# A change to a kernel

A Trainium2 kernel in raw Bass. Each change is traced through the code before it is run; then its result is given, and at the end why.

## The inputs

From the reference program:

~~~python
D_MODEL = 1024
BATCH = 1
SEQ = 1024
DEPTH = 1
CHUNK = 64
Q_BLOCK = 128
MIX_WIDTH = D_MODEL
MLA_HEADS = 4
QK_NOPE_DIM = 128
QK_ROPE_DIM = 64
V_HEAD_DIM = 128
Q_LORA_RANK = 256
KV_LORA_RANK = 128
MLA_WIDTH = MLA_HEADS * V_HEAD_DIM
POOL_WIDTH = MIX_WIDTH - MLA_WIDTH
POOL_WINDOWS = (2, 4, 8, 16)
POOL_GROUPS = len(POOL_WINDOWS)
POOL_GROUP_DIM = POOL_WIDTH // POOL_GROUPS
IN_COLS = Q_LORA_RANK + KV_LORA_RANK + QK_ROPE_DIM + POOL_WIDTH
D_FF = ((8 * D_MODEL + 3 * 256 - 1) // (3 * 256)) * 256
ROPE_THETA = 10000.0
EPS = 1e-6
SM_SCALE = (QK_NOPE_DIM + QK_ROPE_DIM) ** -0.5
N_MOD = 6
kernel_name = "hybrid_mla_pool_adaln_block"
_drawn_inputs = setup_inputs
def setup_inputs(seed: int = 0) -> dict:
    key = jax.random.key(seed)
    ks = jax.random.split(key, 24)
    f32 = jnp.float32
    nrm = lambda k, shape, s: jax.random.normal(k, shape, f32) * s
    gain = lambda k, shape: 1.0 + 0.05 * jax.random.normal(k, shape, f32)
    x = jax.random.normal(ks[0], (BATCH, SEQ, D_MODEL), f32)
    c = jax.random.normal(ks[1], (BATCH, D_MODEL), f32)
    offset = jax.random.randint(ks[2], (BATCH, 1), 0, 8192, dtype=jnp.int32)
    positions = offset + jnp.arange(SEQ, dtype=jnp.int32)[None, :]
    return {
        "x": x,
        "c": c,
        "positions": positions,
        "w_ada": nrm(ks[3], (DEPTH, D_MODEL, N_MOD * D_MODEL), 0.5 * D_MODEL ** -0.5),
        "b_ada": nrm(ks[4], (DEPTH, N_MOD * D_MODEL), 0.02),
        "g_mix": gain(ks[5], (DEPTH, D_MODEL)),
        "w_in": nrm(ks[6], (DEPTH, D_MODEL, IN_COLS), D_MODEL ** -0.5),
        "g_q": gain(ks[7], (DEPTH, Q_LORA_RANK)),
        "g_kv": gain(ks[8], (DEPTH, KV_LORA_RANK)),
        "w_uq": nrm(ks[9], (DEPTH, Q_LORA_RANK, MLA_HEADS, QK_NOPE_DIM + QK_ROPE_DIM), Q_LORA_RANK ** -0.5),
        "w_uk": nrm(ks[10], (DEPTH, KV_LORA_RANK, MLA_HEADS, QK_NOPE_DIM), KV_LORA_RANK ** -0.5),
        "w_uv": nrm(ks[11], (DEPTH, KV_LORA_RANK, MLA_HEADS, V_HEAD_DIM), KV_LORA_RANK ** -0.5),
        "w_pool": nrm(ks[12], (DEPTH, POOL_GROUPS, POOL_GROUP_DIM, POOL_GROUP_DIM), POOL_GROUP_DIM ** -0.5),
        "pool_scale": gain(ks[13], (DEPTH, POOL_WIDTH)),
        "w_o": nrm(ks[14], (DEPTH, MIX_WIDTH, D_MODEL), MIX_WIDTH ** -0.5),
        "g_ffn": gain(ks[15], (DEPTH, D_MODEL)),
        "w_gate": nrm(ks[16], (DEPTH, D_MODEL, D_FF), D_MODEL ** -0.5),
        "w_up": nrm(ks[17], (DEPTH, D_MODEL, D_FF), D_MODEL ** -0.5),
        "w_down": nrm(ks[18], (DEPTH, D_FF, D_MODEL), D_FF ** -0.5),
        "g_final": gain(ks[19], (D_MODEL,)),
    }
def setup_inputs(seed=0):
    import zlib
    import numpy as np
    out = dict(_drawn_inputs(seed))
    spreads = {}
    factors = {'g_mix': 5.294,
     'g_q': 8.0,
     'g_kv': 8.0,
     'w_uk': 2.846,
     'pool_scale': 5.703,
     'g_ffn': 3.862}
    for name, (base, spread) in spreads.items():
        noise = np.random.default_rng([zlib.crc32(name.encode()), seed]).standard_normal(out[name].shape)
        drawn = base * np.exp(spread * noise) if base else spread * noise
        out[name] = __import__('jax').numpy.asarray(drawn.astype(out[name].dtype))
    for name, factor in factors.items():
        out[name] = (out[name] * factor).astype(out[name].dtype)
    return out
~~~

## The kernel

This version passes the check below. Parts that the changes do not touch are left out, as marked.

~~~python
from contextlib import ExitStack
import numpy as np
import concourse.bass as bass
from concourse import mybir
ALU = mybir.AluOpType
ACT = mybir.ActivationFunctionType
AX = mybir.AxisListType
F32 = mybir.dt.float32
F32R = mybir.dt.float32r
BF16 = mybir.dt.bfloat16
I32 = mybir.dt.int32
P = 128
SEQ = 1024
D = 1024
KT = D // P
NT = SEQ // P
HALF = 512
HEADS = 4
NOPE = 128
ROPE = 64
RH = ROPE // 2
QR = 256
LAT = 128
VD = 128
TM = QR + LAT + ROPE
TMW = TM + ROPE
# ... lines 27 to 31 left out
NC = FT // 2
HK = KT // 2
EPS = 1e-6
SCALE = float((NOPE + ROPE) ** -0.5)
MASKED = -float(2.0 ** 100)
HI, LO = 0, 1
# ... lines 38 to 40 left out
N_ROWS = 48 + 8 + 8 + 4
ROW_MIX, ROW_FFN, ROW_POOL = 48, 56, 64
# ... lines 43 to 51 left out
def hybrid_block(nc, x, c, positions, w_ada, b_ada, g_mix, w_in, g_q, g_kv, w_uq, w_uk, w_uv,
# ... lines 53 to 57 left out
    def at(name, kb, shape, dt=F32):
        return nc.alloc_sbuf_tensor_at(name, shape, dt, offset=base + int(kb * KB))
    def sem(name):
        return enter(nc.semaphore(name))
    X = at("X", 0, [P, NT, D])
# ... lines 63 to 69 left out
    WP = at("WP", 24.5, [P, 2, GROUPS, P], F32R)
# ... lines 71 to 77 stand in the diff
    QS = at("QS", 64, [P, HEADS, SEQ], F32R)
    WTM = at("WTM", 96, [P, 2, KT, TM], F32R)
    WTMraw = at("WTMraw", 110, [P, KT, TM])
# ... lines 81 to 83 left out
    WUVraw = at("WUVraw", 122, [P, HEADS, VD])
    WU = at("WU", 124, [P, 2, 2, KT, P], F32R)
    WUraw = at("WUraw", 124, [P, 2, 2, KT, P])
    ADAS = at("ADAS", 124, [P, 4, 4, HALF])
# ... lines 88 to 94 left out
    TMO = at("TMO", 156, [P, NT, TMW])
    JUNK = at("JUNK", 188, [P, SEQ])
    ACC = at("ACC", 172, [P, 2, HALF])
# ... lines 98 to 102 left out
    GQ = at("GQ", 194, [P, QR])
    GKV = at("GKV", 195, [P, LAT])
    ROWS = at("ROWS", 195.5, [P, P])
    ANG = at("ANG", 176, [P, NT, RH])
# ... lines 107 to 113 stand in the diff
    WO0raw = at("WO0raw", 140, [P, KT, HALF])
# ... lines 115 to 122 left out
    JUNK2 = at("JUNK2", 180, [P, SEQ])
# ... lines 124 to 153 left out
    IDENT = at("IDENT", 196, [P, P])
    ONES = at("ONES", 196.5, [P, P])
# ... lines 156 to 158 left out
    def small(name, n, dt=F32):
        nonlocal o
        t = at(name, o, [P, n], dt)
        o += (4 * n + 31) // 32 * 32 / KB
        return t
# ... lines 164 to 169 stand in the diff
    POSI = small("POSI", NT, I32)
    POSF = small("POSF", NT)
    FREQ = small("FREQ", RH)
    INV = small("INV", 16)
    SS = small("SS", 16)
    VAR = small("VAR", 16)
    RS = small("RS", 16)
# ... lines 177 to 179 left out
    NEGM = small("NEGM", 32)
    SUM = small("SUM", 32)
# ... lines 182 to 185 left out
    SS4 = small("SS4", 4)
    RS3 = small("RS3", NT)
    assert o <= 199.8
    GT1 = at("GT1", 199.8125, [P, D])
    GT2 = at("GT2", 203.8125, [P, D])
# ... lines 191 to 197 stand in the diff
        qr_done qr_raw qr_rot qr_dup qr_T qr_hi qr_lo qn_done qn_hi qn_lo ql_done ql_hi ql_lo
# ... lines 199 to 201 left out
        tw_in tw_sum tw_out a11_out a22_out s_out a12_out""".split()
# ... lines 203 to 209 stand in the diff
    wu_in = [sem(f"wu_in{i}") for i in range(2)]
    wo_in = [sem(f"wo_in{i}") for i in range(4)]
    B = {}
    def counted_on(name, of, so_far):
        S[name], B[name] = S[of], so_far
    counted_on("d_hi", "lt_hi", NT)
    counted_on("d_ready", "lt_lo", NT)
# ... lines 217 to 229 stand in the diff
    counted_on("w12next_hi", "wuv_hi", 1)
    counted_on("w12next_ready", "wp_ready", 1)
    counted_on("xd_in", "wtm1", 16)
# ... lines 233 to 239 stand in the diff
    win_d = w_in.rearrange("l (k p) n -> p (l k) n", p=P)
# ... lines 241 to 244 left out
    hs_d = nc.dram_tensor("h_scratch", (7, NC, P, HALF), F32, kind="Internal").ap()
# ... lines 246 to 258 stand in the diff
        return ap.rearrange("p a b -> p (a b)")
    def tok(t):
        return slice(t * P, (t + 1) * P)
    def half(i):
        return slice(i * HALF, (i + 1) * HALF)
# ... lines 264 to 270 left out
    GORDER = list(range(GROUPS - 1, -1, -1))
# ... lines 272 to 314 left out
    @block.sync
# ... lines 316 to 348 stand in the diff
        sp.dma_start(GKV[:], g_kv.rearrange("l n -> (l n)").partition_broadcast(P)).then_inc(S["gkv_in"], 16)
        sp.wait_ge(S["gt_zero"], 1)
        sp.dma_start(GT1[0:1, :], b_ada[:, 2 * D:3 * D]).then_inc(S["gt_in"], 16)
# ... lines 352 to 370 stand in the diff
        sp.dma_start(WUQraw[:], wuq_d).then_inc(S["wuq_in"], 16)
        sp.dma_start(WUKraw[:], w_uk.rearrange("l c h d -> c (l h) d")).then_inc(S["wuk_in"], 16)
        sp.wait_ge(S["ql_done"], 8)
        for i in range(4):
            sp.dma_start(WO0raw[:, 2 * i:2 * i + 2, :], wo_d[:, 2 * i:2 * i + 2, half(0)]).then_inc(wo_in[i], 16)
        for q in range(N_MOD):
            if q >= 4:
                sp.wait_ge(S["mod_step"], B["mod_step"] + q - 3)
            ch, t = 6 + q // KT, q % KT
            sp.dma_start(MODRING[q % 4][:], ada_d[:, t, ch * HALF:(ch + 1) * HALF]).then_inc(mod_in[q % 4], 16)
        for n_, tiles in ((4, (7, 6, 3, 2)), (NT, (5, 4))):
# ... lines 382 to 385 left out
        for k in WO1_ORDER:
            sp.dma_start(WOraw[1][k], wo_d[:, k, half(1)]).then_inc(wo_in[k % 4], 16)
# ... lines 388 to 442 left out
        for n in range(NC):
            last = n == NC - 1
# ... lines 445 to 522 left out
    def _(pool):
        steps = 0
        def then(ins):
            nonlocal steps
            steps += 1
            ins.then_inc(S["pool_step"], 1)
            pool.wait_ge(S["pool_step"], steps)
        then(pool.memset(IDENT[:], 0.0))
        then(pool.affine_select(out=IDENT[:], in_=IDENT[:], compare_op=ALU.not_equal, fill=1.0, base=0,
                                pattern=[[-1, P]], channel_multiplier=1))
# ... lines 533 to 538 left out
        pool.memset(ONES[:], 1.0).then_inc(S["pool_const"], 1)
        pool.memset(GT1[:], 0.0).then_inc(S["gt_zero"], 1)
        for i in range(4):
# ... lines 542 to 556 stand in the diff
        for table, trig in ((0, COS), (1, SIN)):
# ... lines 558 to 560 left out
        both = TMO[:, :, QR + LAT:TMW].rearrange("p t (c a d) -> p t c a d", c=2, a=2)
        def twice(ap):
            return ap.rearrange("p t (o d) -> p t o d", o=1).broadcast_to([P, NT, 2, RH])
# ... lines 564 to 570 stand in the diff
        pool.tensor_scalar(flat(WP[:, HI]), flat(WPraw[:]), 1.0, 0.0, ALU.mult, ALU.add).then_inc(S["wp_hi"], 1)
        pool.wait_ge(S["wuv_in"], 16)
        pool.tensor_scalar(flat(WUV[:, HI]), flat(WUVraw[:]), 1.0, 0.0, ALU.mult, ALU.add).then_inc(S["wuv_hi"], 1)
# ... lines 574 to 602 left out
        for q in range(N_MOD):
            ch, t = divmod(q, KT)
# ... lines 605 to 668 left out
        for pair in range(1, NC):
# ... lines 670 to 676 left out
        def gated_in(j, part, c_, t):
            then(pool.tensor_tensor(part[:, j, :], part[:, j, :], GT2[:, half(c_)], ALU.mult))
            pool.tensor_tensor(XD[t][:, half(c_)], XD[t][:, half(c_)], part[:, j, :], ALU.add).then_inc(S["xd_part"], 1)
        pool.wait_ge(S["gt_ready"], 4)
# ... lines 681 to 691 left out
        for j in range(4):
            pool.wait_ge(S["ss3"], B["ss3"] + 4 + j + 1)
            pool.tensor_tensor(XD[4 + j][:, half(1)], XD[4 + j][:, half(1)], GT1[:, half(1)], ALU.mult).then_inc(S["xd_gain"], 1)
    @block.scalar
# ... lines 696 to 736 stand in the diff
                act.wait_ge(S["u_done"], 2 * i + hf + 1)
                act.activation(U[:, g, PADW + hf * HALF:PADW + (hf + 1) * HALF], PS[:, hf, :], ACT.Copy).then_inc(S["u_out"], 1)
        def lt_hi(t):
            act.wait_ge(S["lt_T"], t + 1)
            b = 2 + t % 4
            act.activation(LT[:, :, HI, tok(t)], PS[:, b, 0:3 * P].rearrange("p (k n) -> p k n", k=3), ACT.Copy)
            act.activation(KRT[:, HI, tok(t)], PS[:, b, 3 * P:], ACT.Copy).then_inc(S["lt_hi"], 1)
        def pooled_hi(i):
            g = GORDER[i]
            act.wait_ge(S["pooled"], i + 1)
# ... lines 747 to 752 stand in the diff
# ... lines 753 to 756 left out
        act.activation(WUQ[:, HI].rearrange("p k h d -> p (k h d)"), WUQraw[:].rearrange("p k h d -> p (k h d)"),
                       ACT.Copy).then_inc(S["wuq_hi"], 1)
        u_out(3)
        act.wait_ge(S["wukT"], 1)
        act.activation(WUK[:, HI].rearrange("p h c -> p (h c)"), PS[:, 6, :], ACT.Copy).then_inc(S["wuk_hi"], 1)
        for i, t in enumerate(BLOCKS):
            act.wait_ge(S["qr_done"], i + 1)
            act.activation(QRAW[:, t].rearrange("p h d -> p (h d)"), PS[:, 2 + i % 2, 0:HEADS * ROPE], ACT.Copy).then_inc(S["qr_raw"], 1)
            if i % 2 == 1:
                pooled_hi(i // 2)
        def pm_y(m):
            g, hf = GORDER[m // 2], m % 2
            act.wait_ge(S["pm_done"], m + 1)
            act.activation(HTf[:, 4 + g, half(hf)], PS[:, m % 2, :], ACT.Copy,
                           scale=COLS[:, ROW_POOL + g:ROW_POOL + g + 1]).then_inc(S["pm_y"], 1)
        def ql_hi(i):
            hf, h = 1 - i // 4, i % 4
# ... lines 774 to 794 left out
        def softmax_exp(n_, b, h):
# ... lines 796 to 800 left out
            act.activation(PR[:, h, 0:(b + 1) * P], flat(PS[:, sl:sl + 2, :])[:, 0:(b + 1) * P], ACT.Exp,
                           scale=SCALE, bias=NEGM[:, m:m + 1], accum_out=SUM[:, m:m + 1]).then_inc(S["exp_done"], 1)
# ... lines 803 to 824 left out
        def pm_hi(i):
            g, hf = GORDER[i // 2], i % 2
# ... lines 827 to 861 left out
        def modulate2(t):
            act.wait_ge(S["t2"], t + 1)
            act.wait_ge(S["modcols"], 2)
            for k in range(KT):
                bank = 4 + 2 * (t % 2) + k // 4
                out_ = HBf[:, k // HK, 2, k % HK, tok(t)] if t < 4 else HTf[:, k, tok(t)]
                last = act.activation(out_, PS[:, bank, (k % 4) * P:(k % 4 + 1) * P], ACT.Identity,
                                      scale=G2[:, k:k + 1], bias=MOD[:, 16 + k:17 + k])
# ... lines 870 to 966 left out
        for n in range(1, NC):
            last = n == NC - 1
# ... lines 969 to 1021 left out
        for j in range(4):
            act.wait_ge(S["xd_part"], B["xd_part"] + 8 + j + 1)
            act.wait_ge(S["ss3"], B["ss3"] + 4 + j)
            squares3(XD[4 + j][:, half(1)], HALF, SS4[:, j:j + 1])
        for j in range(4):
            act.wait_ge(S["xd_rest"], B["xd_rest"] + 4 + j + 1)
            act.wait_ge(S["ss3"], B["ss3"] + 8 + j)
# ... lines 1029 to 1031 left out
            act.activation(XD[4 + j][:, half(1)], XD[4 + j][:, half(1)], ACT.Copy, scale=RS3[:, 4 + j:5 + j]).then_inc(S["fin_act"], 1)
    @block.vector
    def _(dve):
        steps = 0
        def then(ins):
            nonlocal steps
            steps += 1
            ins.then_inc(S["dve_step"], 1)
            dve.wait_ge(S["dve_step"], steps)
        def inverse_root(res, ss, cols, width, done):
# ... lines 1042 to 1048 stand in the diff
            then(dve.tensor_scalar(r.bitcast(I32), ri, -1.0, RSQRT_MAGIC, ALU.mult, ALU.add))
            for step in range(3):
                if cols == 1:
                    then(dve.tensor_scalar(rt, r, r, VHALF[:], ALU.mult, ALU.mult))
                else:
                    then(dve.tensor_tensor(rt, r, r, ALU.mult))
                    then(dve.scalar_tensor_tensor(rt, rt, -0.5, v, ALU.mult, ALU.mult))
                ins = dve.scalar_tensor_tensor(r, rt, 1.5, r, ALU.add, ALU.mult)
                if step < 2:
                    then(ins)
            ins.then_inc(done, 1)
        def accumulate(j):
            buf, s, v = ada_piece(j)
            o_, kh = divmod(j, 2)
            ch = DVE_CHUNKS[o_]
            dve.wait_ge(s, v)
            gate_sum = ch in (4, 5, 10, 11)
            if gate_sum:
                dve.wait_ge(S["gt_in"], 16 if ch < 6 else 32)
                acc = (GT1 if ch < 6 else GT2)[:, half(ch % 2)]
            else:
                acc = ACC[:, ch % 2]
                if kh == 0 and o_ >= 2:
                    dve.wait_ge(S["colsum"], o_ - 1)
            for t in range(4):
                cs = CS[:, 4 * kh + t:4 * kh + t + 1]
                if not gate_sum and kh == 0 and t == 0:
                    ins = dve.tensor_scalar(acc, buf[:, t, :], cs, None, ALU.mult)
                else:
                    ins = dve.scalar_tensor_tensor(acc, buf[:, t, :], cs, acc, ALU.mult, ALU.add)
                if t < 3:
                    then(ins)
            ins.then_inc(S["acc_done"], 1)
            dve.wait_ge(S["acc_done"], j + 1)
        def xn1(t):
# ... lines 1084 to 1091 stand in the diff
        for t in range(NT):
            ins = dve.tensor_scalar(ANG[:, t, :], FREQ[:], POSF[:, t:t + 1], None, ALU.mult)
        then(ins)
        for turns in (4096.0, 1.0):
            then(dve.tensor_scalar(TURN[:], ANG[:], float(1 / (2 * np.pi * turns)), ROUND_MAGIC, ALU.mult, ALU.add))
            then(dve.tensor_scalar(TURN[:], TURN[:], -ROUND_MAGIC, None, ALU.add))
            for part in two_pi_parts():
# ... lines 1099 to 1134 stand in the diff
        def gate(n_):
            dve.wait_ge(S["colsum"], (3, 4, 9, 10)[n_])
# ... lines 1137 to 1145 stand in the diff
        then(dve.tensor_tensor(SIN[:], SQUART[:], SQUART[:], ALU.mult))
# ... lines 1147 to 1165 stand in the diff
            dve.wait_ge(S["lt_hi"], t + 1)
            b = 2 + t % 4
            dve.tensor_tensor(LT[:, :, LO, tok(t)], PS[:, b, 0:3 * P].rearrange("p (k n) -> p k n", k=3),
                              LT[:, :, HI, tok(t)].bitcast(F32), ALU.subtract)
            lo(KRT[:, LO, tok(t)], PS[:, b, 3 * P:], KRT[:, HI, tok(t)], S["lt_lo"])
        def pooled(i):
# ... lines 1172 to 1174 left out
            dve.scalar_tensor_tensor(U[:, g, PADW:], sums, 1.0 / 2 ** (g + 1), U[:, g, PADW:],
                                     ALU.mult, ALU.subtract).then_inc(S["pooled"], 1)
        lt_lo(0)
# ... lines 1178 to 1200 stand in the diff
            dve.wait_ge(S["pool_hi"], i + 1)
            lo(UR[:, g, PADW:], U[:, g, PADW:], POOLHI[:, g], S["pool_lo"])
# ... lines 1203 to 1205 left out
        dve.wait_ge(S["wuk_hi"], 1)
# ... lines 1207 to 1212 stand in the diff
            lo(HT[:, LO, 4 + g, half(hf)], HTf[:, 4 + g, half(hf)], HT[:, HI, 4 + g, half(hf)], S["pm_lo"])
        def ql_lo(i):
            hf, h = 1 - i // 4, i % 4
# ... lines 1216 to 1466 left out
        for pair in range(1, NC):
            last = pair == NC - 1
# ... lines 1469 to 1520 left out
            dve.tensor_tensor(XD[t][:, half(c_)], XD[t][:, half(c_)], DTMP[:, j % 2, :], ALU.add).then_inc(S["xd_rest"], 1)
# ... lines 1522 to 1529 left out
        for j in range(4):
            rest(4, j, 4 + j, 0)
            dve.wait_ge(S["ss3"], B["ss3"] + 8 + j + 1)
# ... lines 1533 to 1538 left out
    def _(pe):
# ... lines 1540 to 1545 left out
        def col_sum(o_):
            ch = DVE_CHUNKS[o_]
# ... lines 1548 to 1601 stand in the diff
                        ).then_inc(S["u_done"], 1)
        def turn_latents(t):
# ... lines 1604 to 1606 left out
                pe.wait_ge(S["lt_lo"], t - 3)
# ... lines 1608 to 1625 stand in the diff
        pe.wait_ge(S["wuq_ready"], 1)
        pe.wait_ge(S["lt_lo"], NT)
        for i, t in enumerate(BLOCKS):
            if i >= 2:
                pe.wait_ge(S["qr_raw"], i - 1)
            product(PS[:, 2 + i % 2, 0:HEADS * ROPE].rearrange("p (h d) -> p h d", h=HEADS),
                    [(LT[:, k, a, tok(t)], WUQ[:, b, k, :, NOPE:]) for k in range(2) for a, b in PASSES]).then_inc(S["qr_done"], 1)
# ... lines 1633 to 1635 left out
        for m in range(2 * GROUPS):
            g, hf = GORDER[m // 2], m % 2
# ... lines 1638 to 1642 left out
        def q_nope(i):
            hf, h = 1 - i // 4, i % 4
            if i == 0:
                pe.wait_ge(S["wuk_ready"], 1)
            if i >= 2:
                pe.wait_ge(S["qn_lo"], i - 1)
            product(PS[:, 4 + i % 2, :], [(WUQ[:, a, k, h, 0:NOPE], LT[:, k, b, half(hf)]) for k in range(2) for a, b in PASSES]
                    ).then_inc(S["qn_done"], 1)
# ... lines 1651 to 1656 stand in the diff
        def turn_rope(i):
# ... lines 1658 to 1660 left out
                pe.wait_ge(S["qr_lo"], i - 1)
# ... lines 1662 to 1667 stand in the diff
# ... lines 1668 to 1771 left out
        def stage(n, p, m):
# ... lines 1773 to 1802 left out
            for z, (l, r) in enumerate(terms):
                ins = pe.matmul(PS[:, bank, :], l, r, start=fresh and z == 0, stop=z == len(terms) - 1,
                                skip_group_check=not fresh)
# ... lines 1806 to 1859 left out
~~~

## The check

Each version is built for the chip and then run in the instruction-level simulator with its race detector on. The run must end, and the outputs must be finite and agree with the reference within bounds. A version can fail by a data race, a semaphore race, a deadlock, NaN or inf, wrong values, a read of memory that it has not written, or a refusal by the build. The simulator fills memory that was never written with NaN and refuses most reads of bytes that still belong to an earlier tile.

## Change 1, to the kernel above

~~~diff
--- before.py
+++ after.py
@@ -71,7 +71,6 @@
     WPraw = at("WPraw", 26.5, [P, GROUPS, P])
     HT = at("HT", 32, [P, 2, KT, SEQ], F32R)
     HTf = at("HTf", 64, [P, KT, SEQ])
-    ADA0 = at("ADA0", 32, [P, 4, 4, HALF])
     QRAW = at("QRAW", 32, [P, NT, HEADS, ROPE])
     QN = at("QN", 40, [P, 2, 2, HALF], F32R)
     POOLHI = at("POOLHI", 64, [P, GROUPS, SEQ], F32R)
@@ -107,7 +106,8 @@
     TURN = at("TURN", 177, [P, NT, RH])
     SHALF = at("SHALF", 178, [P, NT, RH])
     SQUART = at("SQUART", 179, [P, NT, RH])
-    SHROW = at("SHROW", 180, [P, 2, HALF])
+    SCROW = at("SCROW", 180, [P, 2, HALF])
+    BROW = at("BROW", 182, [P, HALF])
     QH0 = at("QH0", 124, [P, HEADS, 2, HALF], F32R)
     QL0 = at("QL0", 156, [P, HEADS, 2, HALF], F32R)
     WO0lo = at("WO0lo", 140, [P, KT, HALF], F32R)
@@ -164,6 +164,7 @@
     COLS = small("COLS", N_ROWS)
     MOD = small("MOD", 32)
     G1 = small("G1", KT)
+    SHP = small("SHP", 2 * KT, F32R)
     G2 = small("G2", KT)
     CT = small("CT", KT)
     CS = small("CS", KT)
@@ -191,7 +192,7 @@
     PS = enter(nc.psum_tensor("PS", [P, 8, HALF], F32))
     names = """c_in rows_in pos_in freq_in gq_in gkv_in gt_in wp_in wuv_in wuq_in wuk_in gfin_in out_done
         pool_const act_silu ang_ready sin_ready trig_ready dve_step pool_step
-        ss1 rs1 xn1 t1 gt_zero acc_done sh1_rows sh1_out sh1_sum colsum modcols gt_ready rowsT
+        ss1 rs1 xn1 t1 gt_zero acc_done sc1_rows sc1_out sc1_sum colsum modcols gt_ready rowsT
         hmod h_hi h_ready wtm_hi wtm_ready tm_done tm_out tm_norm kr_ready ckv_hi ckv_ready
         wu_hi wu_ready u_done u_out windowed pooled lt_T lt_hi lt_lo pool_hi pool_lo wp_hi wp_ready pm_done pm_y pm_hi pm_lo
         wuq_hi wuq_ready wukT wuk_hi wuk_ready wuv_hi wuv_ready
@@ -203,7 +204,7 @@
     S = {n: sem(n) for n in names}
     x_in = [sem(f"x_in{t}") for t in range(NT)]
     sc1_in = [sem(f"sc1_in{i}") for i in range(4)]
-    sh1_in = [sem(f"sh1_in{i}") for i in range(4)]
+    ring_more = [sem(f"ring_more{i}") for i in range(4)]
     ada_in = [sem(f"ada_in{i}") for i in range(2)]
     wtm_in = [sem(f"wtm_in{i}") for i in range(4)]
     S["wtm0"], S["wtm1"], S["wtm2"] = wtm_in[0], wtm_in[1], wtm_in[2]
@@ -217,13 +218,20 @@
     counted_on("d_tile", "tm_done", NT)
     counted_on("d_copied", "tm_out", NT)
     counted_on("d_add", "tm_norm", NT)
-    counted_on("xd_part", "h_ready", NT)
-    counted_on("xd_rest", "h_hi", NT)
-    counted_on("ss3", "hmod", NT)
+    counted_on("xd_part", "h_ready", 2 * KT)
+    counted_on("xd_rest", "h_hi", 2 * KT)
+    counted_on("ss3", "hmod", 1)
+    counted_on("bias_row", "sc1_rows", 2)
+    counted_on("bias_out", "sc1_out", 2)
+    counted_on("bias_all", "sc1_sum", 2)
+    counted_on("sh1_ready", "rowsT", 1)
+    counted_on("tm_sq", "ss1", NT)
+    counted_on("tm_bias", "ang_ready", 1)
+    S["cols"] = S["hmod"]
     counted_on("rs3", "kr_ready", 1)
     counted_on("xd_gain", "lt_T", NT)
     counted_on("fin", "xn1", NT)
-    counted_on("fin_act", "t1", NT)
+    counted_on("fin_act", "t1", 2 * KT)
     counted_on("w12first_in", "wtm0", 16)
     counted_on("w12first_hi", "wp_hi", 1)
     counted_on("w12next_in", "wtm2", 16)
@@ -233,7 +241,7 @@
     counted_on("mod_step", "windowed", GROUPS)
     mod_in = [wtm_in[3], S["wuv_in"], S["wuq_in"], S["wuk_in"]]
     N_MOD = 4 * KT
-    ring_in = [(x_in[e], 32) if e < NT else ((sc1_in + sh1_in)[e - NT], 16) for e in range(16)]
+    ring_in = [(x_in[e], 32) if e < NT else (ring_more[e - NT], 0) if e < NT + 4 else (sc1_in[e - NT - 4], 16) for e in range(16)]
     x_d = x.rearrange("b (t p) d -> (b t) p d", p=P)
     out_d = out.rearrange("b (t p) d -> (b t) p d", p=P)
     ada_d = w_ada.rearrange("l (p t) n -> p (l t) n", t=KT)
@@ -246,13 +254,11 @@
     ts_d = nc.dram_tensor("t_scratch", (4, NC, P, HALF), F32, kind="Internal").ap()
     wo_d = w_o.rearrange("l (k p) n -> p (l k) n", p=P)
     wuq_d = w_uq.rearrange("l (k p) h d -> p (l k) h d", p=P)
-    DVE_CHUNKS = (2, 3, 4, 5, 10, 11)
+    DVE_CHUNKS = (0, 1, 4, 5, 10, 11)
     N_PIECES = 2 * len(DVE_CHUNKS)
     def ada_piece(j):
-        if j < 4:
-            return ADA0[:, j], sc1_in[j], 16
         ring = ADA1 if j < 8 else ADA3
-        return ring[:, j % 2], ada_in[j % 2], 16 * ((j - 4) // 2 + 1)
+        return ring[:, j % 2], ada_in[j % 2], 16 * (j // 2 + 1)
     def ada_source(ch, kh):
         return ada_d[:, 4 * kh:4 * kh + 4, ch * HALF:(ch + 1) * HALF]
     def flat(ap):
@@ -316,33 +322,34 @@
     def _(sp):
         def load_ada(j):
             buf, s, _ = ada_piece(j)
-            if j == 4:
-                sp.wait_ge(S["sh1_rows"], 1)
-            if j >= 4:
+            if j == 0:
+                sp.wait_ge(S["sc1_rows"], 2)
+            if j >= 2:
                 sp.wait_ge(S["acc_done"], j - 1)
             sp.dma_start(buf, ada_source(DVE_CHUNKS[j // 2], j % 2)).then_inc(s, 16)
         sp.dma_start(CT[:], c.rearrange("b (p t) -> p (b t)", t=KT)).then_inc(S["c_in"], 16)
-        def load_sh1(j):
-            sp.dma_start(ADAS[:, j], ada_source(j // 2, j % 2)).then_inc(sh1_in[j], 16)
+        def load_sc1(j):
+            sp.dma_start(ADAS[:, j], ada_source(2 + j // 2, j % 2)).then_inc(sc1_in[j], 16)
+        def load_wtm(i):
+            sp.dma_start(WTMraw[:, 2 * i:2 * i + 2, :], win_d[:, 2 * i:2 * i + 2, 0:TM]).then_inc(wtm_in[i], 16)
         def load_x(t):
             sp.dma_start(X[:, t, :], x_d[t]).then_inc(x_in[t], 16)
-        load_sh1(0)
-        load_ada(0)
+        load_x(0)
+        load_x(1)
         for src, r, n in ((b_ada, 0, 48), (g_mix, ROW_MIX, 8), (g_ffn, ROW_FFN, 8), (pool_scale, ROW_POOL, 4)):
             sp.dma_start(ROWS[r:r + n, :], src.rearrange("l (r n) -> (l r) n", n=P)).then_inc(S["rows_in"], 16)
         sp.dma_start(POSI[:], positions.rearrange("b (t p) -> p (b t)", p=P), allow_slow_non_contiguous=True).then_inc(S["pos_in"], 16)
         sp.dma_start(FREQ[:], freqs.partition_broadcast(P)).then_inc(S["freq_in"], 16)
-        load_sh1(1)
-        load_ada(1)
-        load_sh1(2)
-        load_ada(2)
-        load_sh1(3)
-        load_x(0)
-        load_ada(3)
-        for t in range(1, 4):
-            load_x(t)
-        for i in range(4):
-            sp.dma_start(WTMraw[:, 2 * i:2 * i + 2, :], win_d[:, 2 * i:2 * i + 2, 0:TM]).then_inc(wtm_in[i], 16)
+        load_x(2)
+        load_x(3)
+        load_sc1(0)
+        load_sc1(1)
+        load_wtm(0)
+        load_wtm(1)
+        load_sc1(2)
+        load_sc1(3)
+        load_wtm(2)
+        load_wtm(3)
         for t in range(4, NT):
             load_x(t)
         sp.dma_start(GQ[:], g_q.rearrange("l n -> (l n)").partition_broadcast(P)).then_inc(S["gq_in"], 16)
@@ -352,19 +359,21 @@
         def load_wu(i):
             g = GORDER[i]
             sp.dma_start(WUraw[:, i % 2, LO], win_d[:, :, TM + g * P:TM + (g + 1) * P]).then_inc(wu_in[i % 2], 16)
-        sp.wait_ge(S["sh1_rows"], 1)
+        sp.wait_ge(S["sc1_rows"], 1)
         load_wu(0)
         load_wu(1)
+        for j in range(4):
+            load_ada(j)
+        sp.wait_ge(S["t1"], 2 * KT)
+        sp.dma_start(WPraw[:], w_pool.rearrange("l g c d -> c (l g) d")).then_inc(S["wp_in"], 16)
         load_ada(4)
         load_ada(5)
-        sp.wait_ge(S["t1"], NT)
-        sp.dma_start(WPraw[:], w_pool.rearrange("l g c d -> c (l g) d")).then_inc(S["wp_in"], 16)
-        load_ada(6)
-        load_ada(7)
-        sp.wait_ge(S["tm_done"], NT)
+        sp.wait_ge(S["bias_row"], B["bias_row"] + 1)
         sp.dma_start(WUVraw[:], w_uv.rearrange("l c h v -> c (l h) v")).then_inc(S["wuv_in"], 16)
         sp.wait_ge(S["u_done"], 2)
         load_wu(2)
+        load_ada(6)
+        load_ada(7)
         sp.wait_ge(S["u_done"], 4)
         load_wu(3)
         sp.wait_ge(S["acc_done"], 8)
@@ -542,15 +551,13 @@
             pool.wait_ge(wtm_in[i], 16)
             pool.tensor_scalar(flat(WTM[:, HI, 2 * i:2 * i + 2, :]), flat(WTMraw[:, 2 * i:2 * i + 2, :]),
                                1.0, 0.0, ALU.mult, ALU.add).then_inc(S["wtm_hi"], 1)
-        for t in range(NT):
-            pool.wait_ge(S["hmod"], t + 1)
-            pool.tensor_scalar(HT[:, HI, :, tok(t)], HTf[:, :, tok(t)], 1.0, 0.0, ALU.mult, ALU.add).then_inc(S["h_hi"], 1)
         def wu_hi(g):
             pool.wait_ge(wu_in[g % 2], 16 * (g // 2 + 1))
             pool.tensor_scalar(flat(WU[:, g % 2, HI]), flat(WUraw[:, g % 2, LO]), 1.0, 0.0, ALU.mult, ALU.add).then_inc(S["wu_hi"], 1)
         wu_hi(0)
         wu_hi(1)
-        pool.wait_ge(S["tm_out"], NT)
+        wu_hi(2)
+        pool.wait_ge(S["tm_bias"], B["tm_bias"] + 4)
         pool.wait_ge(S["trig_ready"], 1)
         pool.memset(U[:, :, 0:PADW], 0.0)
         keys = TMO[:, :, QR + LAT:TM].rearrange("p t (a d) -> p t a d", a=2)
@@ -564,7 +571,6 @@
         pool.tensor_tensor(both[:, :, :, 0], twice(ropeK[:, 0, :, 0]), twice(ropeK[:, 1, :, 1]), ALU.subtract)
         then(pool.tensor_tensor(both[:, :, :, 1], twice(ropeK[:, 1, :, 0]), twice(ropeK[:, 0, :, 1]), ALU.add))
         pool.memset(WIN[:, :, 0:PADW], 0.0).then_inc(S["kr_ready"], 1)
-        wu_hi(2)
         pool.wait_ge(S["tm_norm"], NT)
         pool.tensor_scalar(CKV[:, HI], TMO[:, :, QR:QR + LAT], 1.0, 0.0, ALU.mult, ALU.add).then_inc(S["ckv_hi"], 1)
         pool.wait_ge(S["wp_in"], 16)
@@ -696,41 +702,52 @@
     def _(act):
         act.wait_ge(S["c_in"], 16)
         act.activation(CS[:], CT[:], ACT.Silu).then_inc(S["act_silu"], 1)
-        act.wait_ge(S["ang_ready"], 1)
-        act.activation(SHALF[:], ANG[:], ACT.Sin, scale=0.5)
-        act.activation(SQUART[:], ANG[:], ACT.Sin, scale=0.25).then_inc(S["sin_ready"], 1)
         def squares1(t):
             act.wait_ge(x_in[t], 16)
             act.activation(JUNK[:], X[:, t, :], ACT.Square, accum_out=SS[:, t:t + 1]).then_inc(S["ss1"], 1)
             act.wait_ge(S["ss1"], t + 1)
-        def modulate1(t):
-            act.wait_ge(S["t1"], t + 1)
-            act.wait_ge(S["modcols"], 1)
-            for k in range(KT):
-                last = act.activation(HTf[:, k, tok(t)], PS[:, 2 * (t % 2) + k // 4, (k % 4) * P:(k % 4 + 1) * P],
-                                      ACT.Identity, scale=G1[:, k:k + 1], bias=MOD[:, k:k + 1])
-            last.then_inc(S["hmod"], 1)
+        def rows_out(i):
+            act.wait_ge(S["sc1_rows"], i + 1)
+            act.activation(SCROW[0:1, i], PS[0:1, 4 + 2 * i, :], ACT.Copy).then_inc(S["sc1_out"], 1)
+        def scaled_hi(q):
+            hf, k = divmod(q, KT)
+            act.wait_ge(S["t1"], q + 1)
+            act.wait_ge(S["modcols"], 1 if k < 4 else 2)
+            act.activation(HT[:, HI, k, half(hf)], PS[:, k % 4, :], ACT.Copy, scale=G1[:, k:k + 1]).then_inc(S["h_hi"], 1)
         def tm_out(t):
             act.wait_ge(S["tm_done"], t + 1)
-            b = 4 + t % 2
-            act.activation(TMO[:, t, 0:TM], PS[:, b, 0:TM], ACT.Copy)
-            act.activation(JUNK2[:, 0:QR], PS[:, b, 0:QR], ACT.Square, accum_out=SS[:, t:t + 1])
-            act.activation(JUNK2[:, QR:QR + LAT], PS[:, b, QR:QR + LAT], ACT.Square,
-                           accum_out=SS[:, 8 + t:9 + t]).then_inc(S["tm_out"], 1)
-            act.wait_ge(S["tm_out"], t + 1)
-        squares1(0)
-        act.wait_ge(S["sh1_rows"], 1)
-        act.activation(SHROW[0:1], PS[0:1, 4:6, :], ACT.Copy).then_inc(S["sh1_out"], 1)
-        for t in range(1, 4):
+            act.activation(TMO[:, t, 0:TM], PS[:, 4 + t % 4, 0:TM], ACT.Copy).then_inc(S["tm_out"], 1)
+        def tm_squares(t):
+            act.wait_ge(S["tm_bias"], B["tm_bias"] + t // 2 + 1)
+            act.activation(JUNK2[:, 0:QR], TMO[:, t, 0:QR], ACT.Square, accum_out=SS[:, t:t + 1])
+            act.activation(JUNK2[:, QR:QR + LAT], TMO[:, t, QR:QR + LAT], ACT.Square,
+                           accum_out=SS[:, 8 + t:9 + t]).then_inc(S["tm_sq"], 1)
+            act.wait_ge(S["tm_sq"], B["tm_sq"] + t + 1)
+        for t in range(4):
             squares1(t)
-        for t in range(NT):
-            modulate1(t)
-            if t < 4:
-                squares1(t + 4)
-            if t >= 3:
-                tm_out(t - 3)
-        for t in range(NT - 3, NT):
+        rows_out(0)
+        for q in range(4):
+            scaled_hi(q)
+        rows_out(1)
+        for q in range(4, KT):
+            scaled_hi(q)
+        for t in range(4, NT):
+            squares1(t)
+        tm_out(0)
+        tm_out(1)
+        for q in range(KT, KT + 4):
+            scaled_hi(q)
+        tm_out(2)
+        tm_out(3)
+        for q in range(KT + 4, 2 * KT):
+            scaled_hi(q)
+        act.wait_ge(S["ang_ready"], 1)
+        act.activation(SHALF[:], ANG[:], ACT.Sin, scale=0.5)
+        act.activation(SQUART[:], ANG[:], ACT.Sin, scale=0.25).then_inc(S["sin_ready"], 1)
+        for t in range(4, NT):
             tm_out(t)
+        act.wait_ge(S["bias_row"], B["bias_row"] + 1)
+        act.activation(BROW[0:2, 0:TM], PS[0:2, 3, 0:TM], ACT.Copy).then_inc(S["bias_out"], 1)
         def u_out(i):
             g = GORDER[i]
             for hf in range(2):
@@ -747,6 +764,8 @@
             act.wait_ge(S["u_done"], 2 * GROUPS)
             act.activation(POOLHI[:, g], U[:, g, PADW:], ACT.Copy).then_inc(S["pool_hi"], 1)
         u_out(0)
+        for t in range(NT):
+            tm_squares(t)
         u_out(1)
         for t in range(4):
             lt_hi(t)
@@ -1042,7 +1061,8 @@
             v, r, rt, ri = VAR[:, 0:cols], RS[:, 0:cols], RT[:, 0:cols], RI[:, 0:cols]
             if res is not None:
                 r = res
-            then(dve.tensor_scalar(v, ss, 1.0 / width, EPS, ALU.mult, ALU.add))
+            if ss is not None:
+                then(dve.tensor_scalar(v, ss, 1.0 / width, EPS, ALU.mult, ALU.add))
             if cols == 1:
                 dve.tensor_scalar(VHALF[:], v, -0.5, None, ALU.mult)
             then(dve.tensor_scalar(ri, v.bitcast(I32), 1, None, ALU.logical_shift_right))
@@ -1084,8 +1104,6 @@
             dve.tensor_scalar(X[:, t, :], X[:, t, :], RS[:, t:t + 1], None, ALU.mult).then_inc(S["xn1"], 1)
         def lo(out_, full, hi, ready):
             dve.tensor_tensor(out_, full, hi.bitcast(F32), ALU.subtract).then_inc(ready, 1)
-        dve.wait_ge(S["act_silu"], 1)
-        accumulate(0)
         dve.wait_ge(S["pos_in"], 16)
         dve.wait_ge(S["freq_in"], 16)
         then(dve.tensor_copy(POSF[:], POSI[:]))
@@ -1099,36 +1117,50 @@
                 ins = dve.scalar_tensor_tensor(ANG[:], TURN[:], -part * turns, ANG[:], ALU.mult, ALU.add)
                 then(ins)
         dve.sem_inc(S["ang_ready"], 1)
-        for j in range(1, 4):
-            accumulate(j)
-        dve.wait_ge(S["rowsT"], 1)
-        dve.tensor_copy(COLS[:], PS[:, 6, 0:N_ROWS])
+        dve.wait_ge(S["act_silu"], 1)
         def roots1(t0):
             dve.wait_ge(S["ss1"], t0 + 2)
             inverse_root(RS[:, t0:t0 + 2], SS[:, t0:t0 + 2], 2, D, S["rs1"])
             dve.wait_ge(S["rs1"], t0 // 2 + 1)
             xn1(t0)
             xn1(t0 + 1)
-        def h_lo(t):
-            dve.wait_ge(S["h_hi"], t + 1)
-            lo(HT[:, LO, :, tok(t)], HTf[:, :, tok(t)], HT[:, HI, :, tok(t)], S["h_ready"])
-        roots1(0)
-        dve.wait_ge(S["colsum"], 2)
-        dve.wait_ge(S["sh1_sum"], 1)
-        then(dve.tensor_tensor(MOD[:, 0:16], PS[:, 7, 0:16], COLS[:, 0:16], ALU.add))
-        dve.scalar_tensor_tensor(G1[:], MOD[:, 8:16], 1.0, COLS[:, ROW_MIX:ROW_MIX + 8], ALU.add, ALU.mult).then_inc(S["modcols"], 1)
-        for i in range(4):
-            if i == 1:
-                roots1(2)
-            if i == 2:
-                h_lo(0)
+        def scaled_lo(q):
+            hf, k = divmod(q, KT)
+            dve.wait_ge(S["h_hi"], q + 1)
+            dve.scalar_tensor_tensor(HT[:, LO, k, half(hf)], PS[:, k % 4, :], G1[:, k:k + 1],
+                                     HT[:, HI, k, half(hf)].bitcast(F32), ALU.mult, ALU.subtract).then_inc(S["h_ready"], 1)
+        def scale_columns(i):
+            c = slice(8 + 4 * i, 12 + 4 * i)
+            dve.wait_ge(S["sc1_sum"], i + 1)
+            then(dve.tensor_tensor(MOD[:, c], PS[:, 7, c], COLS[:, c], ALU.add))
+            dve.scalar_tensor_tensor(G1[:, 4 * i:4 * i + 4], MOD[:, c], 1.0, COLS[:, ROW_MIX + 4 * i:ROW_MIX + 4 * i + 4],
+                                     ALU.add, ALU.mult).then_inc(S["modcols"], 1)
+        def wtm_lo(i):
             dve.wait_ge(S["wtm_hi"], i + 1)
             lo(flat(WTM[:, LO, 2 * i:2 * i + 2, :]), flat(WTMraw[:, 2 * i:2 * i + 2, :]),
                flat(WTM[:, HI, 2 * i:2 * i + 2, :]), S["wtm_ready"])
-        for t in range(1, NT):
-            h_lo(t)
-            if t in (1, 3):
-                roots1(t + 3)
+        roots1(0)
+        roots1(2)
+        dve.wait_ge(S["rowsT"], 1)
+        dve.tensor_copy(COLS[:], PS[:, 6, 0:N_ROWS]).then_inc(S["cols"], 1)
+        scale_columns(0)
+        scaled_lo(0)
+        wtm_lo(0)
+        scaled_lo(1)
+        scaled_lo(2)
+        wtm_lo(1)
+        scaled_lo(3)
+        scale_columns(1)
+        scaled_lo(4)
+        wtm_lo(2)
+        scaled_lo(5)
+        wtm_lo(3)
+        scaled_lo(6)
+        scaled_lo(7)
+        roots1(4)
+        roots1(6)
+        for q in range(KT, 2 * KT):
+            scaled_lo(q)
         def wu_lo(g):
             dve.wait_ge(S["wu_hi"], g + 1)
             lo(flat(WU[:, g % 2, LO]), flat(WUraw[:, g % 2, LO]), flat(WU[:, g % 2, HI]), S["wu_ready"])
@@ -1137,9 +1169,14 @@
             gt = GT1 if n_ < 2 else GT2
             dve.tensor_copy(gt[:, half(n_ % 2)], PS[:, 6 + n_ % 2 if n_ < 2 else n_ % 2, :]).then_inc(S["gt_ready"], 1)
         wu_lo(0)
+        for j in range(4):
+            accumulate(j)
+        dve.wait_ge(S["colsum"], 2)
+        then(dve.tensor_tensor(MOD[:, 0:8], PS[:, 2, 0:8], COLS[:, 0:8], ALU.add))
+        pair = SHP[:].rearrange("p (k a) -> p k a", a=2)
+        then(dve.tensor_copy(pair[:, :, HI], MOD[:, 0:8]))
+        lo(pair[:, :, LO], MOD[:, 0:8], pair[:, :, HI], S["sh1_ready"])
         wu_lo(1)
-        accumulate(4)
-        accumulate(5)
         dve.wait_ge(S["sin_ready"], 1)
         then(dve.tensor_tensor(COS[:], SHALF[:], SHALF[:], ALU.mult))
         then(dve.tensor_scalar(COS[:], COS[:], -2.0, 1.0, ALU.mult, ALU.add))
@@ -1147,19 +1184,24 @@
         then(dve.tensor_scalar(SIN[:], SIN[:], -4.0, 2.0, ALU.mult, ALU.add))
         dve.tensor_tensor(SIN[:], SIN[:], SHALF[:], ALU.mult).then_inc(S["trig_ready"], 1)
         dve.wait_ge(S["tm_out"], NT)
-        inverse_root(None, SS[:, 0:8], 8, QR, S["rs1"])
+        dve.wait_ge(S["bias_all"], B["bias_all"] + 1)
+        shift = PS[:, 2, 0:TM].rearrange("p (o n) -> p o n", o=1).broadcast_to([P, 2, TM])
+        for i in range(4):
+            dve.tensor_tensor(TMO[:, 2 * i:2 * i + 2, 0:TM], TMO[:, 2 * i:2 * i + 2, 0:TM], shift, ALU.add).then_inc(S["tm_bias"], 1)
+        wu_lo(2)
+        accumulate(4)
+        dve.wait_ge(S["tm_sq"], B["tm_sq"] + NT)
+        dve.tensor_scalar(VAR[:, 0:8], SS[:, 0:8], 1.0 / QR, EPS, ALU.mult, ALU.add)
+        then(dve.tensor_scalar(VAR[:, 8:16], SS[:, 8:16], 1.0 / LAT, EPS, ALU.mult, ALU.add))
+        inverse_root(None, None, 16, None, S["rs1"])
         dve.wait_ge(S["rs1"], 5)
         dve.wait_ge(S["gq_in"], 16)
         dve.wait_ge(S["gkv_in"], 16)
         for t in range(NT):
             ins = dve.scalar_tensor_tensor(TMO[:, t, 0:QR], TMO[:, t, 0:QR], RS[:, t:t + 1], GQ[:], ALU.mult, ALU.mult)
-        then(ins)
-        inverse_root(None, SS[:, 8:16], 8, LAT, S["rs1"])
-        dve.wait_ge(S["rs1"], 6)
         for t in range(NT):
-            dve.scalar_tensor_tensor(TMO[:, t, QR:QR + LAT], TMO[:, t, QR:QR + LAT], RS[:, t:t + 1], GKV[:],
+            dve.scalar_tensor_tensor(TMO[:, t, QR:QR + LAT], TMO[:, t, QR:QR + LAT], RS[:, 8 + t:9 + t], GKV[:],
                                      ALU.mult, ALU.mult).then_inc(S["tm_norm"], 1)
-        wu_lo(2)
         dve.wait_ge(S["ckv_hi"], 1)
         lo(CKV[:, LO], TMO[:, :, QR:QR + LAT], CKV[:, HI], S["ckv_ready"])
         def lt_lo(t):
@@ -1178,23 +1220,22 @@
         lt_lo(1)
         lt_lo(2)
         lt_lo(3)
-        accumulate(6)
         wu_lo(3)
+        accumulate(5)
         dve.wait_ge(S["wp_hi"], 1)
         lo(flat(WP[:, LO]), flat(WPraw[:]), flat(WP[:, HI]), S["wp_ready"])
         dve.wait_ge(S["wuv_hi"], 1)
         lo(flat(WUV[:, LO]), flat(WUVraw[:]), flat(WUV[:, HI]), S["wuv_ready"])
-        accumulate(7)
         pooled(0)
         for t in range(4, NT):
             lt_lo(t)
             if t == 5:
                 pooled(1)
-        gate(0)
-        gate(1)
+        accumulate(6)
         dve.wait_ge(S["wuq_hi"], 1)
         lo(WUQ[:, LO].rearrange("p k h d -> p (k h d)"), WUQraw[:].rearrange("p k h d -> p (k h d)"),
            WUQ[:, HI].rearrange("p k h d -> p (k h d)"), S["wuq_ready"])
+        accumulate(7)
         pooled(2)
         def pool_lo(i):
             g = GORDER[i]
@@ -1207,6 +1248,8 @@
         lo(WUK[:, LO].rearrange("p h c -> p (h c)"), PS[:, 6, :], WUK[:, HI].rearrange("p h c -> p (h c)"), S["wuk_ready"])
         pool_lo(2)
         pool_lo(3)
+        gate(0)
+        gate(1)
         def pm_lo(m):
             g, hf = GORDER[m // 2], m % 2
             dve.wait_ge(S["pm_hi"], m + 1)
@@ -1548,54 +1591,93 @@
             pe.wait_ge(S["acc_done"], 2 * o_ + 2)
             if ch in (4, 5, 10, 11):
                 gt, bank = (GT1, 6 + ch % 2) if ch < 6 else (GT2, ch % 2)
-                if ch == 4:
-                    pe.wait_ge(S["modcols"], 1)
                 pe.matmul(PS[:, bank, :], ONES[:], gt[:, half(ch % 2)], start=True, stop=True).then_inc(S["colsum"], 1)
                 return
             col = 4 * ch
             for j in range(4):
-                ins = pe.matmul(PS[:, 7, col + j:col + j + 1], ACC[:, ch % 2, j * P:(j + 1) * P], ONES[:, 0:1], start=True, stop=True)
+                ins = pe.matmul(PS[:, 2, col + j:col + j + 1], ACC[:, ch % 2, j * P:(j + 1) * P], ONES[:, 0:1], start=True, stop=True)
             ins.then_inc(S["colsum"], 1)
         pe.wait_ge(S["rows_in"], 64)
         pe.transpose(PS[:, 6, 0:N_ROWS], ROWS[0:N_ROWS, :], IDENT[0:N_ROWS, 0:N_ROWS]).then_inc(S["rowsT"], 1)
         pe.wait_ge(S["act_silu"], 1)
-        for ch in range(2):
-            for t in range(KT):
-                if t % 4 == 0:
-                    pe.wait_ge(sh1_in[2 * ch + t // 4], 16)
-                ins = pe.matmul(PS[0:1, 4 + ch, :], CS[:, t:t + 1], ADAS[:, 2 * ch + t // 4, t % 4, :], start=(t == 0), stop=(t == KT - 1))
-        ins.then_inc(S["sh1_rows"], 1)
-        col_sum(0)
-        pe.wait_ge(S["sh1_out"], 1)
-        for k in range(KT):
-            ins = pe.matmul(PS[:, 7, k:k + 1], SHROW[0:1, k // 4, (k % 4) * P:(k % 4 + 1) * P], ONES[0:1, 0:1], start=True, stop=True)
-        ins.then_inc(S["sh1_sum"], 1)
-        col_sum(1)
-        def turn_x1(t):
-            pe.wait_ge(S["xn1"], t + 1)
-            if t >= 2:
-                pe.wait_ge(S["hmod"], t - 1)
-            for k in range(KT):
-                ins = pe.transpose(PS[:, 2 * (t % 2) + k // 4, (k % 4) * P:(k % 4 + 1) * P], X[:, t, k * P:(k + 1) * P], IDENT[:])
-            ins.then_inc(S["t1"], 1)
-        turn_x1(0)
-        turn_x1(1)
-        for t in range(NT):
-            if t < NT - 2:
-                turn_x1(t + 2)
-            pe.wait_ge(S["h_ready"], t + 1)
-            if t >= 2:
-                pe.wait_ge(S["tm_out"], t - 1)
-            for k in range(KT):
-                if t == 0 and k % 2 == 0:
+        def scale_rows(i, kh):
+            if (i, kh) == (1, 0):
+                pe.wait_ge(S["cols"], 1)
+            pe.wait_ge(sc1_in[2 * i + kh], 16)
+            for t in range(4):
+                ins = pe.matmul(PS[0:1, 4 + 2 * i, :], CS[:, 4 * kh + t:4 * kh + t + 1], ADAS[:, 2 * i + kh, t, :],
+                                start=(kh == 0 and t == 0), stop=(kh == 1 and t == 3))
+            if kh == 1:
+                ins.then_inc(S["sc1_rows"], 1)
+        def scale_turn(i):
+            pe.wait_ge(S["sc1_out"], i + 1)
+            for k in range(4):
+                ins = pe.matmul(PS[:, 7, 8 + 4 * i + k:9 + 4 * i + k], SCROW[0:1, i, k * P:(k + 1) * P], ONES[0:1, 0:1],
+                                start=True, stop=True)
+            ins.then_inc(S["sc1_sum"], 1)
+        def turn_x1(hf, k0, tiles):
+            for t in tiles:
+                pe.wait_ge(S["xn1"], t + 1)
+                for k in range(k0, k0 + 4):
+                    q = KT * hf + k
+                    if q >= 4 and t == 4 * hf:
+                        pe.wait_ge(S["h_ready"], q - 3)
+                    ins = pe.transpose(PS[:, k % 4, (t % 4) * P:(t % 4 + 1) * P], X[:, t, k * P:(k + 1) * P], IDENT[:])
+                    if t == 4 * hf + 3:
+                        ins.then_inc(S["t1"], 1)
+        def project(t, k0, k1):
+            if k0 == 0 and t >= 4:
+                pe.wait_ge(S["tm_out"], t - 3)
+            if k0 == 0 and t == 2:
+                pe.wait_ge(S["sc1_out"], 2)
+            if k0 == 0 and t == 3:
+                pe.wait_ge(S["modcols"], 2)
+            for k in range(k0, k1):
+                pe.wait_ge(S["h_ready"], KT * (t // 4) + k + 1)
+                if k % 2 == 0:
                     pe.wait_ge(S["wtm_ready"], k // 2 + 1)
                 for p, (a, b) in enumerate(PASSES):
-                    ins = pe.matmul(PS[:, 4 + t % 2, 0:TM], HT[:, a, k, tok(t)], WTM[:, b, k, :],
-                                    start=(k == 0 and p == 0), stop=(k == KT - 1 and p == 2))
-            ins.then_inc(S["tm_done"], 1)
-        def pool_group(i):
+                    ins = pe.matmul(PS[:, 4 + t % 4, 0:TM], HT[:, a, k, tok(t)], WTM[:, b, k, :],
+                                    start=(k == 0 and p == 0), stop=(k == KT - 1 and p == 2), skip_group_check=True)
+            if k1 == KT:
+                ins.then_inc(S["tm_done"], 1)
+        turn_x1(0, 0, (0, 1))
+        scale_rows(0, 0)
+        turn_x1(0, 0, (2, 3))
+        scale_rows(0, 1)
+        scale_turn(0)
+        scale_rows(1, 0)
+        project(0, 0, 4)
+        scale_rows(1, 1)
+        project(1, 0, 4)
+        scale_turn(1)
+        project(2, 0, 4)
+        turn_x1(0, 4, range(4))
+        project(3, 0, 4)
+        project(0, 4, KT)
+        project(1, 4, KT)
+        turn_x1(1, 0, range(4, NT))
+        project(2, 4, KT)
+        project(3, 4, KT)
+        turn_x1(1, 4, range(4, NT))
+        for t in range(4, NT):
+            project(t, 0, KT)
+            if t == 6:
+                col_sum(0)
+        col_sum(1)
+        def shift_row():
+            pe.wait_ge(S["sh1_ready"], B["sh1_ready"] + 1)
+            for a in (HI, LO):
+                for k in range(KT):
+                    ins = pe.matmul(PS[0:2, 3, 0:TM], SHP[:, 2 * k:2 * k + 2], WTM[:, a, k, :],
+                                    start=(a == HI and k == 0), stop=(a == LO and k == KT - 1))
+            ins.then_inc(S["bias_row"], 1)
+        def shift_all():
+            pe.wait_ge(S["bias_out"], B["bias_out"] + 1)
+            pe.matmul(PS[:, 2, 0:TM], ONES[0:2, :], BROW[0:2, 0:TM], start=True, stop=True).then_inc(S["bias_all"], 1)
+        def pool_group(i, halves=(0, 1)):
             pe.wait_ge(S["wu_ready"], i + 1)
-            for hf in range(2):
+            for hf in halves:
                 if i >= 1:
                     pe.wait_ge(S["u_out"], 2 * i - 1 + hf)
                 product(PS[:, hf, :], [(WU[:, i % 2, a, k, :], HT[:, b, k, half(hf)]) for k in range(KT) for a, b in PASSES]
@@ -1608,18 +1690,19 @@
             for i, c0 in enumerate((0, P, QR, QR + LAT)):
                 ins = pe.transpose(PS[:, 2 + t % 4, i * P:(i + 1) * P], TMO[:, t, c0:c0 + P], IDENT[:])
             ins.then_inc(S["lt_T"], 1)
-        pool_group(0)
+        pool_group(0, (0,))
+        shift_row()
+        pool_group(0, (1,))
+        shift_all()
         pool_group(1)
+        pool_group(2, (0,))
         for t in range(4):
             turn_latents(t)
-        pool_group(2)
+        pool_group(2, (1,))
         for t in range(4, NT):
             turn_latents(t)
-        col_sum(2)
-        col_sum(3)
         pool_group(3)
         pe.wait_ge(S["wuk_in"], 16)
-        pe.wait_ge(S["gt_ready"], 2)
         for h in range(HEADS):
             ins = pe.transpose(PS[:, 6, h * P:(h + 1) * P], WUKraw[:, h, :], IDENT[:])
         ins.then_inc(S["wukT"], 1)
@@ -1651,6 +1734,8 @@
         def q_latent(i):
             h = i % 4
             pe.wait_ge(S["qn_lo"], i + 1)
+            if i < 2:
+                pe.wait_ge(S["gt_ready"], 2 - i)
             if i >= 2:
                 pe.wait_ge(S["ql_lo"], i - 1)
             product(PS[:, 6 + i % 2, :], [(WUK[:, a, h, :], QN[:, i % 2, b, :]) for a, b in PASSES]).then_inc(S["ql_done"], 1)
@@ -1662,6 +1747,9 @@
             for h in range(HEADS):
                 ins = pe.transpose(PS[:, 2 + i % 2, h * P:(h + 1) * P], QRD[:, i % 3, h].rearrange("p a d -> p (a d)"), IDENT[:])
             ins.then_inc(S["qr_T"], 1)
+        pe.wait_ge(S["wuk_ready"], 1)
+        col_sum(2)
+        col_sum(3)
         for i in range(NT):
             q_nope(i)
             if i >= 1:
~~~

### Trace

1. Hunks in order.
- Buffers: ADA0 and SHROW go. SCROW (180 to 184 KiB), BROW (182 to 184) and SHP (64 bytes) come.
- Semaphores: sh1_* becomes sc1_*. bias_row, bias_out, bias_all, sh1_ready, tm_sq, tm_bias and cols are counted on older semaphores. The bases of xd_part, xd_rest, ss3 and fin_act move. ring_more replaces sh1_in.
- DVE_CHUNKS starts 0, 1, and `ada_piece` uses only the rings, with value `16 * (j // 2 + 1)`.
- SP: loads are reordered, and `load_ada(j)` waits `acc_done >= j - 1` from j = 2. `load_ada(6)` and `load_ada(7)` move behind `load_wu(2)` and ahead of `load_wu(3)`.
- Pool: the h_hi work leaves, and wu_hi(2) moves up.
- ACT: scaled_hi reads banks 0 to 3, with rows_out, tm_squares and the BROW copy.
- DVE: scaled_lo, scale_columns, the shift add, one 16-column root, and accumulate(4) to (7) in new places.
- PE: scale_rows, split project over banks 4 to 7, shift_row in bank 3, shift_all in bank 2, pool_group by halves, col_sum(2) and (3) later.

2. Does the head run? PE turns tiles 0 to 3 for k 0..3, so t1 = 4. scale_rows(0) raises sc1_rows to 1, ACT copies after squares1(3), and scale_turn(0) raises sc1_sum to 1. DVE does roots1(0), roots1(2), COLS and scale_columns(0), so modcols = 1. ACT scaled_hi(0) then runs. scaled_lo(0) follows on h_hi >= 1. project(0, 0, 4) needs h_ready 1..4 and wtm_ready 1, 2, all of which DVE issues without waiting on later PE work. The head flows.

3. Bank reuse in the turns. For q = 4 the first transpose waits `h_ready >= 1`, which means scaled_lo(0) has read bank 0. q = 12 waits 9, after scaled_lo(8). project(2) in bank 6 waits sc1_out 2, and project(3) in bank 7 waits modcols 2, after the DVE read of columns 12..15. project(4) waits tm_out 1. Each bank closes on its own wait.

4. Second half. ACT runs squares1(4..7) after scaled_hi(7), and DVE roots1(4) and (6) come after scaled_lo(7). turn_x1(1, 0) gets xn1 5..8. ACT then takes tm_out(0), (1), scaled_hi(8..11), tm_out(2), (3) and scaled_hi(12..15). PE finishes project(2) and (3) before turn_x1(1, 4), so no cycle appears here.

5. Space and aliasing. ADAS[0] and [1] lie at 124 to 140, freed by sc1_rows 1, and load_wu(0) and (1) wait for that. WUVraw (122 to 124) lies on the last LO part of WTM, and SP waits `B["bias_row"] + 1` = 3, after shift_row. BROW shares bytes with SCROW[1], whose reader scale_turn(1) precedes shift_row on PE, and BROW is written after bias_row. JUNK2 writes 180 to 181.5, clear of BROW. The line placing ADA1 is left out.

6. Bias path. acc_done reaches 4 through accumulate(0..3): SP issues load_ada(2) at acc_done 1 and load_ada(3) at 2, and DVE accumulates without waiting on anything later from SP. col_sum(0) and (1) write bank 2 after scaled_lo(14). DVE builds SHP and raises rowsT to 2. shift_row, BROW and shift_all then run, and DVE adds the shift, so ang_ready goes 1 to 5. tm_squares raises ss1 from 8 to 16. The orders hold. The allocations of RT and RI are left out, so their width for 16 columns is not visible.

7. Now SP after `sp.wait_ge(S["bias_row"], ...)`. load_ada(4) and (5) needed acc_done 3 and 4, met. `load_wu(2)` waits u_done 2, from pool_group(0), met. `load_ada(6)` waits `acc_done >= 5`. DVE runs accumulate(4) right after wu_lo(2), and that needs Pool's wu_hi(2), which load_wu(2) feeds; so acc_done becomes 5 and load_ada(6) issues.

8. `load_ada(7)` waits `acc_done >= 6`. The sixth increment comes from accumulate(5). Where does it stand on DVE? After lt_lo(3) the new code reads `wu_lo(3)` and then `accumulate(5)`. wu_lo(3) does `dve.wait_ge(S["wu_hi"], 4)`. The fourth wu_hi is Pool's wu_hi(3), which begins with `pool.wait_ge(wu_in[g % 2], 16 * (g // 2 + 1))` = wu_in[1] >= 32. The only source of the second 16 on wu_in[1] is `load_wu(3)`. SP issues that after load_ada(7) and u_done 4.

9. Is the cycle closed? SP at load_ada(7) waits on DVE accumulate(5); DVE sits in wu_lo(3) waiting on Pool; Pool waits on the DMA that SP has not issued. Can acc_done be 6 some other way? accumulate increments it once per call and then waits `acc_done >= j + 1`, and only calls 0..4 have run, giving 5. col_sum and the gates do not touch it. Could wu_in[1] hold 32 already? load_wu(1) gave 16 and load_wu(3) is the only other odd call. Queue order is fixed within each engine, so every schedule reaches this. The previous version had accumulate(6) ahead of wu_lo(3) and load_ada(7) fed by acc_done 6 from accumulate(5) much earlier, so the new placement creates the cycle.

10. A second place, if the first were absent. SP does `sp.wait_ge(S["acc_done"], 8)` before `sp.dma_start(WUQraw[:], wuq_d)`. DVE now runs accumulate(6), then `dve.wait_ge(S["wuq_hi"], 1)`, and only then accumulate(7), which would make acc_done 8. wuq_hi comes from ACT's copy of WUQraw; the wait before it is in left-out lines, but the data needs that DMA. This is another cycle of the same kind.

11. Later changes briefly. gate(0) and (1) write GT1 after colsum 3 and 4, col_sum(2) and (3) use banks 6 and 7 after wuk_ready 1, and q_latent waits gt_ready 2 for i = 0 and 1 for i = 1. DVE copies gate(0) from bank 6 and gate(1) from bank 7, so i = 0 on bank 6 and i = 1 on bank 7 are both covered once gt_ready has reached 2.

12. Weighing. No earlier race, unwritten read or illegal operand was found before step 8; the unseen RT and RI widths and the ADA1 address are the doubts. The cycle SP load_ada(7), DVE wu_lo(3), Pool wu_hi(3), SP load_wu(3) is certain on every schedule, with a second one behind it at WUQraw. The forecast is that the run stops with engines waiting on each other.

Verdict before the run: it deadlocks (chance of passing: 3 in 100).

### Result

The version failed with a data race.

~~~text
RaceCondition: Single-core race (core 0)
READ(COLS_195) without proper synchronization with prior op WRITE(COLS_195) which is DVE instruction #52, but this READ is only synchronized with DVE instructions through #51.
Prior Instruction I-3230 : DVE TensorCopy wait:S[rowsT]>=1 out=[dt.float32@COLS_195_set:[[68, 128], [1, 68]]] in=[dt.float32@PS_set+3072:[[4096, 128], [1, 68]]]  update:S[hmod]++1
Current Instruction I-3232 : DVE TensorTensor wait:S[sc1_sum]>=1 out=[dt.float32@MOD_196_set+8:[[32, 128], [1, 4]]] in=[dt.float32@PS_set+3592:[[4096, 128], [1, 4]], dt.float32@COLS_195_set+8:[[68, 128], [1, 4]]] op=AluOpType.add  update:S[dve_step]++1
~~~

## Trying a fix

The message says the READ of `COLS_195` by I-3232, the first add in `scale_columns(0)`, is synchronized with DVE only through #51; its WRITE, I-3230, is #52. The change made the `COLS` copy increment `S["cols"]`, on which only PE waits. Formerly `roots1(0)` and its own DVE waits followed the copy; now `scale_columns(0)` waits only for `sc1_sum`, whose PE, ACT and `squares1` chain does not include the copy. DVE must wait for `cols` at 1 before that read; right behind the copy covers every later reader. No other printed DVE read in the change lacks such a wait. Steps 8 to 10 hold as hidden faults: `accumulate(5)` must precede `wu_lo(3)`, and `accumulate(7)` must precede the `wuq_hi` wait.

~~~diff
--- before.py
+++ after.py
@@ -1144,4 +1144,5 @@
         dve.wait_ge(S["rowsT"], 1)
         dve.tensor_copy(COLS[:], PS[:, 6, 0:N_ROWS]).then_inc(S["cols"], 1)
+        dve.wait_ge(S["cols"], 1)
         scale_columns(0)
         scaled_lo(0)
@@ -1221,6 +1222,6 @@
         lt_lo(2)
         lt_lo(3)
+        accumulate(5)
         wu_lo(3)
-        accumulate(5)
         dve.wait_ge(S["wp_hi"], 1)
         lo(flat(WP[:, LO]), flat(WPraw[:]), flat(WP[:, HI]), S["wp_ready"])
@@ -1233,8 +1234,8 @@
                 pooled(1)
         accumulate(6)
+        accumulate(7)
         dve.wait_ge(S["wuq_hi"], 1)
         lo(WUQ[:, LO].rearrange("p k h d -> p (k h d)"), WUQraw[:].rearrange("p k h d -> p (k h d)"),
            WUQ[:, HI].rearrange("p k h d -> p (k h d)"), S["wuq_ready"])
-        accumulate(7)
         pooled(2)
         def pool_lo(i):
~~~

The wait orders the copy before both `COLS` reads; its count of 1 depends on nothing later. `load_ada(5)` is issued before `load_wu(2)`, so `accumulate(5)` can run first, `acc_done` reaches 6, and `load_ada(7)` and `load_wu(3)` follow. `accumulate(7)` then raises `acc_done` to 8 before `wuq_hi` is needed. No increment total or space changes. The remaining risk is left-out code: the `RT` and `RI` widths and aliases with `ADA1`, `COS` or `SIN`. Chance of passing: 77 in 100.

The patched version passed the check.

The run confirms that the two moves and the wait together pass; it was not run on a chip. The wait on `cols` cures the race. No hunk was tested alone, so both cycles stay argued from the code, and the one at `wuq_hi` rests on a left-out wait for WUQraw. The forecast's "both `COLS` reads" is short: each `scale_columns` call has two, and the add into `MOD[:, 0:8]` is another. Given up: the change's places for `accumulate(5)` and `accumulate(7)`.

## Why change 1 failed

The rule that decides the case comes from the message: program order on DVE is not synchronization for a read after a write. In the passing kernel the same copy was followed by `roots1(0)`, whose `then(...)` steps waited on later DVE instructions before COLS was read.

For the cycles of steps 8 to 10 the rule is that an in-order queue must not wait for a count whose increment stands, on another queue, behind work that its own later DMA feeds.

The Trainium skill's VectorE page agrees that DRAIN does not make such a read safe. Its measured stale cases are `[P,1]` scalars and the writer's tail, though. Columns 8..11 of 68 are not the tail, and the wait on `sc1_sum` may give time, so whether a chip would read stale values here is not shown.

The trace in hindsight. Step 2 went wrong: "DVE does roots1(0), roots1(2), COLS and scale_columns(0), so modcols = 1". It followed semaphore counts for progress and assumed the COLS write was visible to the next DVE instruction. The printed lines show a bare `.then_inc(S["cols"], 1)` where neighbours use `then(...)`, and no DVE wait on `cols`. Step 12's "No earlier race" repeats the miss.

The cycle of steps 8 and 9 stands by the printed waits. Step 10's cycle stands too, with the line that waits for WUQraw unprinted. Neither was run, because the race ends the simulation at the head of the kernel.

The patched version has neither cycle: `accumulate(5)` precedes `wu_lo(3)`, and `accumulate(7)` precedes the `wuq_hi` wait. Its pass also answers step 12's doubts about the RT and RI widths and the ADA1 address, as far as the check can see.

To carry over. When a reordering moves work from between a DVE write and its DVE reader, check that the reader still follows a wait implying the write's completion, or an explicit drain; a wait on another engine's semaphore counts only if that increment depends on the write. Do this for the head of the kernel before ranking a later deadlock first.
